# A change to a kernel

A Trainium2 kernel in raw Bass. Each change is traced through the code before it is run; then its result is given, and at the end why.

## The inputs

From the reference program:

~~~python
D_MODEL = 1024
BATCH = 1
SEQ = 512
DEPTH = 1
CHUNK = 64
N_PREV_CHUNKS = 8
BAND_CHUNKS = N_PREV_CHUNKS + 1
N_HEADS = 16
HEAD_DIM = 64
D_ATTN = N_HEADS * HEAD_DIM
D_CONV = D_MODEL
CONV_WIDTH = 3
MAX_REL = 256
D_FF = 4 * D_MODEL
N_BRANCHES = 2
EPS = 1e-6
NEG_INF = -1e30
DEPTH_2 = 2
F32 = jnp.float32
N_MIXERS = 4
GRID_W = 64
MEM_LEN = 256
NORM_EPS = 1e-6
ATT_HEADS = 16
ATT_KV_HEADS = 4
ATT_HEAD_DIM = D_MODEL // ATT_HEADS
ATT_Q_W = ATT_HEADS * ATT_HEAD_DIM
ATT_KV_W = ATT_KV_HEADS * ATT_HEAD_DIM
ROPE_THETA = 10000.0
WINDOW = 128
ATT_BLOCK = 128
NA_ROWS_MAX = 8
NA_COLS = 16
NA_QCOLS = 16
NA_KCOLS = NA_QCOLS + NA_COLS
X_HEADS = 4
X_HEAD_DIM = 128
X_W = X_HEADS * X_HEAD_DIM
HG_KEY_DIM = 128
HG_HEADS = D_MODEL // HG_KEY_DIM
HG_VAL_DIM = D_MODEL // HG_HEADS
HG_W = HG_HEADS * HG_KEY_DIM
HG_CHUNK = 16
SSM_INNER = 2 * D_MODEL
SSM_HEAD_DIM = 64
SSM_HEADS = SSM_INNER // SSM_HEAD_DIM
SSM_GROUPS = 8
SSM_HEADS_PER_GROUP = SSM_HEADS // SSM_GROUPS
def setup_inputs(seed=0):
    out = dict(first_inputs(seed))
    for name, value in second_inputs(seed + 1).items():
        if name != "x":
            out[name + "_2"] = value
    return out
def setup_inputs(seed=0):
    import zlib
    import numpy as np
    out = dict(_drawn_inputs(seed))
    spreads = {}
    factors = {'q_norm_g': 8.0,
     'k_norm_g': 8.0,
     'conv_b': 4.901,
     'b_gate': 8.0,
     'mem_norm_g_2': 4.602,
     'a_sink_2': 8.0,
     'b_lb_logits_2': 60.632,
     'ffn_conv_b_2': 4.283,
     'b_norm_g_2': 8.0}
    for name, (base, spread) in spreads.items():
        noise = np.random.default_rng([zlib.crc32(name.encode()), seed]).standard_normal(out[name].shape)
        drawn = base * np.exp(spread * noise) if base else spread * noise
        out[name] = jnp.asarray(drawn.astype(out[name].dtype))
    for name, factor in factors.items():
        out[name] = (out[name] * factor).astype(out[name].dtype)
    return out
~~~

## The kernel

This version passes the check below. Parts that the changes do not touch are left out, as marked.

~~~python
from contextlib import ExitStack
import numpy as np
import concourse.bass as bass
from concourse import mybir
F32 = mybir.dt.float32
F32R = mybir.dt.float32r
ALU = mybir.AluOpType
ACT = mybir.ActivationFunctionType
P = 128
T = 512
D = 1024
DT = D // P
BLOCKS = T // P
# ... lines 14 to 20 stand in the diff
FF1 = 4 * D
HALF = FF1 // P // 2
AHEAD = 3
P_BUFS = AHEAD + 2
EXT_W = 640
MEM = 256
KV_HEADS = 4
X_HEADS = 4
FF2 = 2816 // P
HG_HEADS, HG_CHUNK = 8, 16
CHUNKS = T // HG_CHUNK
BLOCK_CHUNKS = P // HG_CHUNK
LEAD = {"qkv", "up0", "memkv", "a_in", "a_out", "ffn_in0", "b_in", "b_out", "ffn_in1"}
STAGES = [
    ("qkv", 24, 8), ("conv", 24, 8), ("gate", 16, 8), ("proj", 16, 8), ("out", 8, 8),
    ("up0", HALF, 8), ("down0", 8, HALF), ("up1", HALF, 8), ("down1", 8, HALF),
    ("a_in", 16, 8), ("memkv", 16, 8), ("a_out", 8, 12), ("ffn_in0", 2 * FF2, 8), ("ffn_out0", 8, FF2),
    ("b_in", 44, 8), ("b_out", 8, 12), ("ffn_in1", 2 * FF2, 8), ("ffn_out1", 8, FF2),
# ... lines 39 to 41 left out
for _name, _n in [
    ("norm1_g", 8), ("norm2_g", 8), ("q_g", 1), ("k_g", 1), ("conv_w", 24), ("conv_b", 8), ("b_gate", 16),
    ("norm_g", 64), ("mem_g", 8), ("lb_logits", 32), ("b_norm_g", 8), ("ffn_w", 2 * 3 * FF2), ("ffn_b", 2 * FF2),
# ... lines 45 to 56 left out
CONST_W = _at
# ... lines 58 to 63 left out
class Stage:
    def __init__(self, name, cbs, kt, first_slot, first_cb, prev):
        self.name, self.cbs, self.kt = name, cbs, kt
        self.first_slot, self.first_cb, self.prev = first_slot, first_cb, prev
        self.slots = cbs * kt // SLOT_TILES
# ... lines 69 to 75 stand in the diff
        return self.first_slot + ((c + 1) * self.kt - 1) // SLOT_TILES + 1
    def bank(self, c):
        return (self.first_cb + c) % BANKS
class Order:
    def __init__(self, eng, own):
        self.eng, self.own, self.count, self.last = eng, own, {}, None
    def wait(self):
        if self.last is not None:
            self.eng.wait_ge(*self.last)
    def __call__(self, ins, sem=None):
        sem = self.own if sem is None else sem
# ... lines 87 to 92 left out
class Joined:
    def __init__(self, first, tiles, second):
        self.first, self.tiles, self.second = first, tiles, second
    def __getitem__(self, index):
        _, k, cols = index
        return self.first[:, k, cols] if k < self.tiles else self.second[:, k - self.tiles, cols]
# ... lines 99 to 103 left out
def build(nc, stream, x_in, mem_in, consts_in, rope_in, params_in, masks_in, ext_in, out):
    stages = {}
    slot = cb = 0
    prev = None
    for name, cbs, kt in STAGES:
        prev = stages[name] = Stage(name, cbs, kt, slot, cb, prev)
        slot += prev.slots
        cb += cbs
        assert prev.cbs % BANKS == 0
    n_slots = slot
    assert n_slots % RING == 0
    with ExitStack() as ctx:
        def sem(name):
            return ctx.enter_context(nc.semaphore(name))
        KB = 1024
        base = (nc.sbuf_base + 63) // 64 * 64
# ... lines 120 to 127 stand in the diff
        consts = sb("consts", [CONST_W], 96 * KB)
        at = 96 * KB + -(-4 * CONST_W // 32) * 32
        masks = sb("masks", [MASK_W], at, mybir.dt.uint8)
        at += -(-MASK_W // 32) * 32
        params = sb("params", [PARAM_W], at)
        at += -(-4 * PARAM_W // 32) * 32
        small = {}
        for name, n in [("zero", 1), ("k_g8", 1), ("half_gate_b", 16), ("lower", 16), ("one_less", 16), ("eps_d", 1), ("eps_q", 1),
# ... lines 136 to 139 left out
            small[name] = sb(name, [n], at)
            at += -(-4 * n // 32) * 32
        at = (at + 63) // 64 * 64
        rope = sb("rope", [2, T], at)
        ffn_tmp = sb("ffn_tmp", [2, T], at)
        at += 4 * KB
        rstd_in = sb("rstd_in", [T], at)
        at += 2 * KB
        arena = at
        assert base + arena + 96 * KB <= nc.sbuf_usable_end, (base + arena + 96 * KB, nc.sbuf_usable_end)
        def ar(name, shape, kb, dtype=F32):
            return sb(name, shape, arena + int(kb * KB), dtype)
        square = ar("square", [2, T], 70)
        rms = ar("rms", [T], 74)
# ... lines 154 to 158 left out
        o_lo1 = ar("o_lo1", [DT, T], 0, F32R)
        o_hi1 = ar("o_hi1", [DT, T], 32, F32R)
        y_conv = ar("y_conv", [DT, T], 48)
        y_lo = ar("y_lo", [DT, T], 48, F32R)
        y_hi = ar("y_hi", [DT, T], 16, F32R)
        v_feat = ar("v_feat", [2, T], 64)
        toeplitz = ar("toeplitz", [2, T], 78)
        probs = ar("probs", [P_BUFS, T], 82)
        probs_t = ar("probs_t", [2, T], 92)
# ... lines 168 to 182 left out
        probs2 = ar("probs2", [P_BUFS, T], 56)
        probs2_t = ar("probs2_t", [2, T], 66)
        y_all = sb("y_all", [DT, T], 64 * KB)
        hid_hi = ar("hid_hi", [FF2, T], 0, F32R)
        hid_lo = ar("hid_lo", [FF2, T], 44, F32R)
# ... lines 188 to 210 left out
        acc = [ctx.enter_context(nc.psum_tensor(f"acc{i}", [P, T], F32)) for i in range(BANKS)]
        ps_s = [ctx.enter_context(nc.psum_tensor(f"ps_s{i}", [P, T], F32)) for i in range(2)]
        ps_t = ctx.enter_context(nc.psum_tensor("ps_t", [P, T], F32))
        ps_o = ctx.enter_context(nc.psum_tensor("ps_o", [P, T], F32))
        params_loaded = sem("params_loaded")
        x_loaded = [sem(f"x_loaded{i}") for i in range(X_PARTS)]
        small_in = sem("small_in")
        masks_loaded = sem("masks_loaded")
        rope_loaded = sem("rope_loaded")
# ... lines 220 to 225 stand in the diff
        for s in stages.values():
            s.free = sem(f"free_{s.name}")
        dve_own = sem("dve_own")
        setup_done = sem("setup_done")
        setup_act = sem("setup_act")
        h_ready = sem("h_ready")
        o_ready = sem("o_ready")
        y_ready = sem("y_ready")
        m_ready = sem("m_ready")
        u_ready = sem("u_ready")
        hid_ready = sem("hid_ready")
        x_ready = sem("x_ready")
# ... lines 238 to 282 left out
        units1, units_win, units_x = [], [], [[], []]
        for h in range(HEADS):
# ... lines 285 to 293 left out
            for t in range(BLOCKS):
                lo, hi = max(0, t - 1), min(BLOCKS, t + 2)
                m = CONST_COLS["win_mask"] + (lo - t + 1) * P
                units_win.append(Unit(
                    q=q_win[off:off + HEAD_DIM, h // 2, t * P:(t + 1) * P], k=k_win[off:off + HEAD_DIM, kv // 2, lo * P:hi * P],
                    width=(hi - lo) * P, bias=consts[:, m:m + (hi - lo) * P], scale=1.0, sink=(param("sink", h), small["neg_sink"][:, h:h + 1]),
                    v=[v_win[:, b, kv * HEAD_DIM:(kv + 1) * HEAD_DIM] for b in range(lo, hi)],
                    out_part=off, out_cols=(t * P, (t + 1) * P), last=h % 2 == 1 and t == BLOCKS - 1,
                    dst=o2[:, h // 2, :]))
        for layer in range(2):
            for h in range(X_HEADS):
                for t in range(BLOCKS):
                    units_x[layer].append(Unit(
                        q=xq[:, h, t * P:(t + 1) * P], k=mem_k[layer][:, h, :], width=MEM, bias=small["zero"][:].to_broadcast([P, MEM]),
                        scale=float(P) ** -0.5, sink=None, v=[mem_v[layer][:, b, h * P:(h + 1) * P] for b in range(MEM // P)],
                        out_part=0, out_cols=(t * P, (t + 1) * P), last=t == BLOCKS - 1,
                        dst=o2[:, h + (0 if layer else DT), :]))
        CONV_TILES = stages["conv"].cbs * DT // len(units1)
        conv_turn = lambda c: ((c + 1) * DT - 1) // CONV_TILES + 1
        XQ_FIRST, XQ_TILES = 13, 3
        xq_turn = lambda c: ((c - XQ_FIRST + 1) * DT - 1) // XQ_TILES + 1
        MEM_INPUT = xq_turn(stages["a_in"].cbs - 1)
        MEM_SUMS = MEM_INPUT + DT // 2 + 1
        MEM_LEAD = [MEM_INPUT + 1 + k for k in range(4)] + [MEM_SUMS, MEM_SUMS, MEM_SUMS + 1, MEM_SUMS + 2]
        MEM_FIRST, MEM_TILES = MEM_LEAD[-1] + 2, 3
        mem_turn = lambda c: MEM_FIRST + ((c - BANKS + 1) * DT - 1) // MEM_TILES + 1
        A_OUT_TURNS = [2, 3, 4, 5, 6, 7, 8, 9, 10, 12, 15]
        X_FIRST = len(units_win)
# ... lines 322 to 327 stand in the diff
            sp.dma_start(w_raw[:, 0, :], stream[0]).then_inc(loaded[0], 16)
            sp.dma_start(params[:], params_in).then_inc(params_loaded, 16)
            for i in range(X_PARTS):
                part = slice(i * DT // X_PARTS, (i + 1) * DT // X_PARTS)
                sp.dma_start(x_res[:, part, :], x_in[:, part, :]).then_inc(x_loaded[i], 16)
            sp.dma_start(w_raw[:, 1, :], stream[1]).then_inc(loaded[1], 16)
            sp.dma_start(consts[:], consts_in).then_inc(small_in, 16)
            for s in range(2, RING):
                sp.dma_start(w_raw[:, s, :], stream[s]).then_inc(loaded[s], 16)
# ... lines 337 to 343 stand in the diff
                sp.wait_ge(x_ready, 3 * DT + i + 2)
                sp.dma_start(out[:, i:i + 2, :], x_res[:, i:i + 2, :]).then_inc(stored, 16)
            sp.wait_ge(stored, 16 * DT // 2)
# ... lines 347 to 363 stand in the diff
                for s in range(RING):
                    split(it, s)
        def lagged(cbs, first, upto):
            plan, nxt = {}, 0
            for c in range(first, cbs + 1):
                n_ = min(upto - nxt, upto if c == cbs else min(2, c - nxt))
# ... lines 370 to 373 left out
        def _(pe):
            n = {"sq": 0, "y": 0, "rms": 0, "v": 0, "unit": 0, "o": 0, "h": 0}
            t_free = []
            def take_t(sem_, value):
                if t_free:
                    pe.wait_ge(*t_free[0])
                t_free[:] = [(sem_, value)]
            def three_passes(st, ps, s, t, x_hi, x_lo, k, cols):
                hi, lo = w_hi[:, s, t, :], w_lo[:, s, t, :]
                nc.tensor.matmul(ps, hi, x_hi[:, k, 0:cols], start=(k == 0), stop=False)
                nc.tensor.matmul(ps, hi, x_lo[:, k, 0:cols], start=False, stop=False)
                mm = nc.tensor.matmul(ps, lo, x_hi[:, k, 0:cols], start=False, stop=(k == st.kt - 1))
# ... lines 386 to 406 stand in the diff
                    if k == 0:
                        bank_free(st, c)
                    if tile % SLOT_TILES == 0:
                        pe.wait_ge(split_made, st.first_slot + tile // SLOT_TILES + 1)
                    three_passes(st, acc[st.bank(c)][:, 0:cols], (st.first_slot + tile // SLOT_TILES) % RING,
                                 tile % SLOT_TILES, x_hi, x_lo, k, cols)
            def lead(st, x_hi, x_lo, ready, then=None):
                for k in range(st.kt):
                    ready(k)
                    lead_step(st, k, x_hi, x_lo)
                    if then is not None:
                        then(k)
            def block_tiles(st, first, end, x_hi, x_lo, cols=T):
                for tile in range(first, end):
                    c, k = divmod(tile, st.kt)
                    if k == 0:
                        bank_free(st, c)
                    if tile % SLOT_TILES == 0:
                        pe.wait_ge(split_made, st.first_slot + tile // SLOT_TILES + 1)
                    three_passes(st, acc[st.bank(c)][:, 0:cols], (st.first_slot + tile // SLOT_TILES) % RING,
                                 tile % SLOT_TILES, x_hi, x_lo, k, cols)
            def block_at(st, c, x_hi, x_lo):
                block_tiles(st, c * st.kt, (c + 1) * st.kt, x_hi, x_lo)
            def looped(st, body, x_hi, x_lo, ready=None, then=None):
                if st.lead:
# ... lines 432 to 442 stand in the diff
                if i == 0:
                    n["rms"] += 1
                    take_t(rms_ready, n["rms"])
                pe.wait_ge(sq_ready, n["sq"] + 1)
                nc.tensor.matmul(ps_t[:, 0:cols], ones, sq[:, n["sq"] % sq.shape[1], 0:cols],
                                 start=(i == 0), stop=(i == tiles - 1)).then_inc(sq_used, 1)
                n["sq"] += 1
# ... lines 450 to 452 left out
            def transpose_v(st, c, src, blocks=BLOCKS):
                n["v"] += 1
                take_t(v_ready, n["v"])
                pe.wait_ge(st.free, c + 1)
                for b in range(blocks):
                    mm = nc.tensor.transpose(ps_t[:, b * P:(b + 1) * P], src[:, b * P:(b + 1) * P], const("ident"))
                mm.then_inc(vt_done, 1)
            def rotate(st, i):
                take_t(rope_done, i + 1)
                pe.wait_ge(st.free, i + 1)
                src = q_win[:, i, :] if i < DT else k_win[:, i - DT, :]
                nc.tensor.matmul(ps_t[:], const("rot"), src, start=True, stop=True).then_inc(rope_rot, 1)
            def attention(units, p, p_t, also):
                u0 = n["unit"]
                def scores(i):
                    if i >= len(units):
                        return
                    u = units[i]
                    if u0 + i >= 2:
                        pe.wait_ge(s_used, u0 + i - 1)
                    nc.tensor.matmul(ps_s[(u0 + i) % 2][:, 0:u.width], u.q, u.k, start=True, stop=True).then_inc(s_ready, 1)
                def turn(i):
                    u = units[i]
                    take_t(pt_ready, u0 + i + 1)
                    pe.wait_ge(pn_ready, u0 + i + 1)
                    src = p[:, (u0 + i) % P_BUFS, :]
                    for b in range(u.width // P):
                        mm = nc.tensor.transpose(ps_t[:, b * P:(b + 1) * P], src[:, b * P:(b + 1) * P], const("ident"))
                    mm.then_inc(pt_made, 1)
                def weigh(i):
                    u = units[i]
                    if n["o"]:
                        pe.wait_ge(o_taken, n["o"])
                    pe.wait_ge(pt_ready, u0 + i + 1)
                    rows = u.v[0].shape[1]
                    for b in range(u.width // P):
                        mm = nc.tensor.matmul(ps_o[u.out_part:u.out_part + rows, u.out_cols[0]:u.out_cols[1]], u.v[b],
                                              p_t[:, (u0 + i) % 2, b * P:(b + 1) * P],
                                              start=(b == 0), stop=(b == u.width // P - 1))
                    mm.then_inc(pv_done, 1)
                    if u.last:
                        n["o"] += 1
                for i in range(AHEAD + 1):
                    scores(i)
                for i in range(len(units)):
                    scores(i + AHEAD + 1)
                    turn(i)
                    if i:
                        weigh(i - 1)
                    for work in also.get(i, []):
                        work()
                weigh(len(units) - 1)
                n["unit"] += len(units)
# ... lines 506 to 510 left out
            lead(st, h_hi, h_lo, waits_for(h_ready, 0), first_norm)
            n["h"] += DT
            plan = lagged(st.cbs, BANKS, 2 * DT)
            for c in range(BANKS, st.cbs):
                block_at(st, c, h_hi, h_lo)
# ... lines 516 to 519 left out
            transpose_v(st, st.cbs - 1, v_feat[:, (st.cbs - 1) % 2, :])
            pe.wait_ge(v_ready, n["v"])
            pe.wait_ge(qk_ready, 2 * DT)
            conv_st = stages["conv"]
            attention(units1, probs, probs_t, {
# ... lines 525 to 540 stand in the diff
                       then=input_norm if half == 0 else None)
                looped(stages[f"down{half}"], 4, u_hi, u_lo, ready=waits_for(u_ready, half * HALF))
            n["h"] += DT
            def post_norm():
                n["rms"] += 1
                n["y"] += 1
                take_t(rms_ready, n["rms"])
# ... lines 548 to 554 left out
                nc.tensor.matmul(ps_o[:], const("ones"), normed[:, 1, :], start=True, stop=True).then_inc(y_rstd, 1)
                n["o"] += 1
            def conv_mlp(layer):
                looped(stages[f"ffn_in{layer}"], 4, h_hi, h_lo, ready=waits_for(h_ready, n["h"]), then=input_norm)
                n["h"] += DT
# ... lines 560 to 566 stand in the diff
            def mixer_out(st, x_hi):
                for c in range(BANKS, st.cbs):
                    block_at(st, c, x_hi, o_lo2)
                post_norm()
            st = stages["a_in"]
            lead(st, h_hi, h_lo, waits_for(h_ready, n["h"]), input_norm)
            n["h"] += DT
            plan = lagged(XQ_FIRST, BANKS, 10)
            for c in range(BANKS, XQ_FIRST):
                block_at(st, c, h_hi, h_lo)
# ... lines 577 to 581 left out
            mem_st = stages["memkv"]
# ... lines 583 to 588 left out
            also = {i: [] for i in range(len(units_win) + len(units_x[0]))}
# ... lines 590 to 598 left out
            for i in range((mem_st.cbs - BANKS) * DT // MEM_TILES):
                first = BANKS * DT + MEM_TILES * i
                also[MEM_FIRST + i].append(lambda first=first: block_tiles(mem_st, first, first + MEM_TILES, h_hi, h_lo, MEM))
            def mem_ready():
                pe.wait_ge(stages["a_in"].free, stages["a_in"].cbs)
                pe.wait_ge(mem_st.free, mem_st.cbs)
            also[X_FIRST - AHEAD - 2].append(mem_ready)
            out_st = stages["a_out"]
            def out_lead(k):
                pe.wait_ge(o_ready, DT + k + 1)
# ... lines 609 to 619 left out
            lead(st, h_hi, h_lo, waits_for(h_ready, n["h"]), input_norm)
            n["h"] += DT
            def head_in(h, j):
                if h < HG_HEADS:
                    first = (X_HEADS + 5 * h) * DT
# ... lines 625 to 628 left out
            def out_lead(k):
                pe.wait_ge(o_ready, DT + 12 + k + 1)
                lead_step(stages["b_out"], k, o_hi3, o_lo2)
            first = X_HEADS * DT
            block_tiles(st, first, first + B_IN_TILES, h_hi, h_lo)
            pe.wait_ge(st.free, X_HEADS)
# ... lines 635 to 637 left out
            def head_scores(h, part):
# ... lines 639 to 656 left out
                if part == 0:
                    if h:
                        pe.wait_ge(hg_chain, h)
                    else:
                        pe.wait_ge(s_used, n["unit"])
# ... lines 662 to 679 left out
            def head_updates(h, d):
                bank = ps_s[1 - d]
# ... lines 682 to 684 left out
                for b in range(BLOCKS - 1):
                    src = b + d
# ... lines 687 to 704 left out
            for h in range(HG_HEADS):
# ... lines 706 to 711 left out
                transpose_v(st, X_HEADS + 5 * h + 1, hg_in[h % 2][:, 1, :])
                head_in(h + 1, 2)
                if h:
                    sum_square(0, 1, const("ones"), sq=ffn_tmp[:, 0:1, :])
# ... lines 716 to 729 left out
            out_lead(10)
            head_out(HG_HEADS - 1)
            sum_square(0, 1, const("ones"), sq=ffn_tmp[:, 0:1, :])
            out_lead(11)
            mixer_out(stages["b_out"], o_hi3)
# ... lines 735 to 741 stand in the diff
                    act.wait_ge(sq_used, n["sq"] - bufs + 1)
                nc.scalar.activation(sq[:, n["sq"] % bufs, 0:cols], src, ACT.Square).then_inc(sq_ready, 1)
# ... lines 744 to 749 stand in the diff
                        act.wait_ge(y_sq_used, DT * n["y"] + i - 1)
                    if i < DT - 1:
                        act.wait_ge(st.free, i + 1)
                        src = y_all[:, i, :]
                    else:
                        act.wait_ge(slot_done, st.made(i))
                        src = acc[st.bank(i)][:]
                    nc.scalar.activation(sq[:, i % 2, :], src, ACT.Square).then_inc(y_sq, 1)
                n["y"] += 1
                root(n["y"], 1.0 / D, small["eps_d"][:], BLOCKS, summed=y_sum)
            def root(sums, scale, eps, cols=T, dst=rms, summed=sq_used):
                act.wait_ge(summed, sums)
                if n["rms"]:
# ... lines 763 to 774 stand in the diff
                        return
                    u, b = units[i], (u0 + i) % P_BUFS
                    act.wait_ge(s_used, u0 + i + 1)
                    nc.scalar.activation(p[:, b, 0:u.width], p[:, b, 0:u.width], ACT.Exp, scale=-1.0,
                                         bias=small["neg_max"][:, b:b + 1],
                                         accum_out=small["row_sum"][:, b:b + 1]).then_inc(p_ready, 1)
                    if u.sink is not None:
                        nc.scalar.activation(small["sink_exp"][:, b:b + 1], u.sink[0], ACT.Exp,
                                             bias=small["neg_max"][:, b:b + 1]).then_inc(sink_ready, 1)
                    if u.heads_bias is not None and i >= BLOCKS:
                        load_bias(i + BLOCKS)
                def take(i):
                    u, b = units[i], (u0 + i) % 2
                    act.wait_ge(pt_made, u0 + i + 1)
                    if u0 + i >= 2:
                        act.wait_ge(pv_done, u0 + i - 1)
                    nc.scalar.activation(p_t[:, b, 0:u.width], ps_t[:, 0:u.width], ACT.Copy).then_inc(pt_ready, 1)
                def load_bias(i):
                    if i >= len(units) or not units[i].heads_bias[1]:
                        return
                    h = units[i].heads_bias[0]
                    if h >= 2:
                        act.wait_ge(s_used, u0 + i - BLOCKS)
                    act.dma_start(toeplitz[:, h % 2, :], ext_in[h]).then_inc(bias_in[h % 2], 16)
# ... lines 799 to 858 stand in the diff
            def head_in(h):
                for j in (2, 3):
                    head_act(h, j, ACT.Sigmoid, hg_sig)
                head_act(h, 0, ACT.Silu, hg_silu_q)
                head_act(h - 1, 4, ACT.Silu, hg_silu_g)
            def head_square(h):
                act.wait_ge(hg_o, h + 1)
                squared(ps_o[:], sq=ffn_tmp[:, 0:1, :])
            def head_root():
                root(n["sq"], 1.0 / P, small["eps_v"][:], dst=ffn_tmp[:, 1, :])
            def head_keys(h, d):
                act.wait_ge(hg_ket, 2 * h + d + 1)
                if h:
                    act.wait_ge(hg_u, 2 * h - 1 + d)
# ... lines 873 to 878 stand in the diff
                    nc.scalar.activation(f_, f_, ACT.Ln).then_inc(hg_ln, 1)
                for d, (qd, grow) in enumerate([(hg_qd_f, hg_grow_f), (hg_qd_b, hg_grow_b)]):
                    act.wait_ge(hg_cum, 2 * h + d + 1)
                    b_ = hg_in[h % 2][:, 2 + d, :]
                    nc.scalar.activation(qd[:], b_, ACT.Exp).then_inc(hg_exp, 1)
                    nc.scalar.activation(grow[:], b_, ACT.Exp, scale=-1.0).then_inc(hg_exp, 1)
                for d, way in enumerate("fb"):
                    act.wait_ge(hg_rest, 2 * h + d + 1)
                    end, near, rest = (end_f, end_b)[d][:, 1:CHUNKS + 1], (near_f, near_b)[d][:], hg_in[h % 2][:, 2 + d, :]
# ... lines 888 to 906 stand in the diff
        def _(dve):
            step = Order(dve, dve_own)
            n = {"y": 0, "rms": 0, "v": 0, "unit": 0, "sink": 0}
            def split(src, hi, lo, sem_, gain=None):
                step.wait()
                if gain is None:
                    step(nc.vector.tensor_copy(hi, src))
                    step.wait()
                    step(nc.vector.tensor_tensor(lo, src, f32(hi), ALU.subtract), sem_)
                else:
                    step(nc.vector.tensor_scalar(hi, src, gain, None, ALU.mult))
                    step.wait()
                    step(nc.vector.scalar_tensor_tensor(lo, src, gain, f32(hi), ALU.mult, ALU.subtract), sem_)
            def invert_rms(dst, src=rms, cols=T):
                n["rms"] += 1
                dve.wait_ge(rms_ready, n["rms"])
                step.wait()
                step(nc.vector.reciprocal(dst[:, 0:cols], src[:, 0:cols]), rms_used)
            def layer_input(src, gain, cols=T, tiles=range(DT)):
                for i in tiles:
                    split(src[:, i, 0:cols], h_hi[:, i, 0:cols], h_lo[:, i, 0:cols], h_ready, gain(i))
# ... lines 928 to 945 left out
            def take(st, c, dst):
                dve.wait_ge(slot_done, st.made(c))
# ... lines 948 to 961 left out
            def scaled(st, c, dst, factor=None):
                cols = dst.shape[-1]
                dve.wait_ge(slot_done, st.made(c))
                step.wait()
                src, by = acc[st.bank(c)][:, 0:cols], rstd_in[:, 0:cols]
# ... lines 967 to 980 left out
            def attention(units, p, also):
                u0 = n["unit"]
                def top(i):
                    u, b = units[i], (u0 + i) % P_BUFS
                    dve.wait_ge(s_ready, u0 + i + 1)
                    if u.heads_bias is not None and u.heads_bias[1]:
                        h = u.heads_bias[0]
                        dve.wait_ge(bias_in[h % 2], 16 * (h // 2 + 1))
                        dve.wait_ge(*step(nc.vector.memset(toeplitz[0:CHUNK, h % 2, T - CHUNK:T], NEG)))
                    if u0 + i >= P_BUFS:
                        dve.wait_ge(pt_made, u0 + i - P_BUFS + 1)
                    step(nc.vector.tensor_tensor_reduce(p[:, b, 0:u.width], ps_s[(u0 + i) % 2][:, 0:u.width], u.bias, -u.scale,
                                                        3e38 if u.sink is None else u.sink[1], ALU.add, ALU.min,
                                                        small["neg_max"][:, b:b + 1]), s_used)
                def scale(i):
                    u, b = units[i], (u0 + i) % P_BUFS
                    total = small["row_sum"][:, b:b + 1]
                    dve.wait_ge(p_ready, u0 + i + 1)
                    if u.sink is not None:
                        n["sink"] += 1
                        dve.wait_ge(sink_ready, n["sink"])
                        step(nc.vector.tensor_scalar(total, total, small["sink_exp"][:, b:b + 1], None, ALU.add))
                        step.wait()
                    inverse = step(nc.vector.reciprocal(small["inv_sum"][:, b:b + 1], total))
                    dve.wait_ge(*inverse)
                    step(nc.vector.tensor_scalar(p[:, b, 0:u.width], p[:, b, 0:u.width], small["inv_sum"][:, b:b + 1], None,
                                                 ALU.mult), pn_ready)
                    if i + AHEAD < len(units):
                        top(i + AHEAD)
                def out_of(i):
                    if units[i].last:
                        dve.wait_ge(pv_done, u0 + i + 1)
                        step.wait()
                        step(nc.vector.tensor_copy(units[i].dst, ps_o[:]), o_taken)
                step.wait()
                for i in range(AHEAD):
                    top(i)
                for i in range(len(units)):
                    scale(i)
                    for work in also.get(i, []):
                        work()
                    if i:
                        out_of(i - 1)
                out_of(len(units) - 1)
                n["unit"] += len(units)
# ... lines 1026 to 1079 left out
            def conv(c):
# ... lines 1081 to 1095 left out
            also = {i: [] for i in range(len(units1) + 1)}
# ... lines 1097 to 1109 left out
            for i in range(DT):
                for b in range(2):
                    g = gates[:, DT * b + i, :]
                    dve.wait_ge(slot_done, st.made(2 * i + b))
# ... lines 1114 to 1119 left out
            for i in range(DT):
                dve.wait_ge(slot_done, st.made(i))
# ... lines 1122 to 1126 left out
            for half in range(2):
                st = stages[f"up{half}"]
                for i in range(HALF):
                    t_ = u_tmp[:, i % 2, :]
                    dve.wait_ge(slot_done, st.made(i))
# ... lines 1132 to 1137 left out
                for i in range(DT):
                    dve.wait_ge(slot_done, st.made(i))
                    step.wait()
                    step(nc.vector.tensor_tensor(x_res[:, i, :], acc[st.bank(i)][:], x_res[:, i, :], ALU.add), st.free)
            def conv_mlp(layer, next_gain):
                invert_rms(rstd_in)
                st = stages[f"ffn_in{layer}"]
                def conv(i):
# ... lines 1146 to 1155 left out
                def hidden(i):
                    up, t_ = hid_tmp[:, i, :], ffn_tmp[:, i % 2, :]
                    scaled(st, 2 * i + 1, up)
                    dve.wait_ge(gelu_ready, layer * FF2 + i + 1)
# ... lines 1160 to 1198 left out
            def mem_block(c):
                layer, j = divmod(c, 8)
# ... lines 1201 to 1204 left out
            def mem_tokens(c):
                layer, j = divmod(c, 8)
                if j >= 4:
                    tok_v(mem_v[layer][:, :, (j - 4) * P:(j - 3) * P])
            also = {i: [] for i in range(len(units_win) + len(units_x[0]))}
            for c in range(XQ_FIRST, st.cbs):
                also[xq_turn(c)].append(lambda c=c: scaled(st, c, xq[:, c - 12, :]))
            also[MEM_INPUT].append(lambda: dve.wait_ge(mem_loaded, 16))
# ... lines 1213 to 1292 left out
            def head_levels(h):
                def decayed(dst, src, d, side, level, half, done=None):
                    by = near_of(d, side, level)
                    if half is None:
                        src, dst, by = by_chunk(src), by_chunk(dst), by.unsqueeze(2).to_broadcast([P, CHUNKS, HG_CHUNK])
                    else:
                        m = 2 << level
                        pick = lambda ap: ap.rearrange("p (s x c t) -> p s x c t", x=2, c=m, t=HG_CHUNK)[:, :, half]
                        src = pick(src)
# ... lines 1302 to 1323 left out
            def head_scores(h, part):
                dve.wait_ge(hg_st, 3 * h + part + 1)
                into = [hg_s_f, hg_s_b]
                def keep(d, level, bank, at, done=None):
                    m = MASK_COLS["fb"[d] + str(level)]
                    mask = masks[:, m:m + (P if level == 0 else P // 2)]
                    if level == 0:
                        dst = into[d][:]
                        dims = [P, BLOCKS, P]
                        src = bank[:, at:at + T].rearrange("p (b n) -> p b n", n=P)
                        mask = mask.unsqueeze(1).to_broadcast(dims)
                    else:
# ... lines 1336 to 1338 left out
                        src = bank[:, at:at + T // 2].rearrange("p (b s t) -> p b s t", b=BLOCKS, t=half)
# ... lines 1340 to 1354 left out
            def head_states(h):
                for d, state in enumerate([hg_state_f, hg_state_b]):
# ... lines 1357 to 1359 left out
                    for i in range(BLOCKS - 1):
                        b = BLOCKS - 2 - i if d else i
                        done = hg_chain if d and i == BLOCKS - 2 else None
# ... lines 1363 to 1438 left out
def layout(a):
# ... lines 1440 to 1444 left out
    conv = [win[24 + 8 * part + i] for i in range(DT) for part in (1, 2, 0)]
    proj = [blocks[w][i] for i in range(DT) for w in ("w_attn_proj", "w_conv_proj")]
    perm = [4 * (2 * (s // 8) + s % 2) + (s % 8) // 2 for s in range(HEADS)]
    cols = np.concatenate([np.arange(h * HEAD_DIM, (h + 1) * HEAD_DIM) for h in perm])
    a_in, a_out, b_out = a["a_w_in_2"][0], a["a_w_out_2"][0], a["b_w_out_2"][0]
    a_in = np.concatenate([a_in[:, cols], a_in[:, D:]], 1)
    a_out = np.concatenate([a_out[cols], a_out[D:]], 0)
    b_in = weight_tiles(a["b_w_in_2"][0]).reshape(-1, DT, P, P)
    b_in = [b_in[40 + i] for i in range(X_HEADS)] + [b_in[8 * part + h] for h in range(HG_HEADS) for part in range(5)]
    def ffn_in(layer):
# ... lines 1455 to 1461 left out
    at = 0
    for name, cbs, kt in STAGES:
        if name in LEAD:
            lead = tiles[at:at + BANKS * kt]
# ... lines 1466 to 1489 left out
~~~

## The check

Each version is built for the chip and then run in the instruction-level simulator with its race detector on. The run must end, and the outputs must be finite and agree with the reference within bounds. A version can fail by a data race, a semaphore race, a deadlock, NaN or inf, wrong values, a read of memory that it has not written, or a refusal by the build. The simulator fills memory that was never written with NaN and refuses most reads of bytes that still belong to an earlier tile.

## Change 1, to the kernel above

~~~diff
--- before.py
+++ after.py
@@ -14,7 +14,7 @@
 EPS = 1e-6
 NEG = -1e30
 X_PARTS = 4
-RING = 4
+RING = 6
 SLOT_TILES = 8
 BANKS = 4
 HEADS, HEAD_DIM, CHUNK, MAX_REL = 16, 64, 64, 256
@@ -69,7 +69,7 @@
         self.lead = name in LEAD
         self.free = None
     def made(self, c):
-        if self.lead and isinstance(c, int) and c < BANKS:
+        if self.lead and c < BANKS:
             return self.first_slot + BANKS * self.kt // SLOT_TILES
         if self.kt % SLOT_TILES == 0:
             return c * (self.kt // SLOT_TILES) + self.first_slot + self.kt // SLOT_TILES
@@ -120,8 +120,8 @@
         def sb(name, shape, offset, dtype=F32):
             return nc.alloc_sbuf_tensor_at(name, [P] + list(shape), dtype, offset=base + offset)
         w_raw = sb("w_raw", [RING, D], 0)
-        w_hi = sb("w_hi", [RING, SLOT_TILES, P], 16 * KB, F32R)
-        w_lo = sb("w_lo", [RING, SLOT_TILES, P], 32 * KB, F32R)
+        w_lo = sb("w_lo", [RING, SLOT_TILES, P], 0, F32R)
+        w_hi = sb("w_hi", [RING, SLOT_TILES, P], 24 * KB, F32R)
         x_res = sb("x_res", [DT, T], 48 * KB)
         h_hi = sb("h_hi", [DT, T], 64 * KB, F32R)
         h_lo = sb("h_lo", [DT, T], 80 * KB, F32R)
@@ -220,6 +220,7 @@
         mem_loaded = sem("mem_loaded")
         loaded = [sem(f"loaded{i}") for i in range(RING)]
         bias_in = [sem(f"bias_in{i}") for i in range(2)]
+        zero_made = sem("zero_made")
         hi_made = sem("hi_made")
         split_made = sem("split_made")
         slot_done = sem("slot_done")
@@ -322,6 +323,16 @@
         B_IN_TILES = 3
         HEAD_TILES = [0, 8, 16, 26, 36, 40]
         b_in_turn = lambda j: ((j + 1) * DT - 1) // B_IN_TILES
+        def conv_slots(i):
+            return stages["conv"].first_slot + CONV_TILES * i // SLOT_TILES
+        def win_slots(i):
+            xq_tiles = min(XQ_FIRST * DT + XQ_TILES * i, stages["a_in"].cbs * DT)
+            mem_tiles = BANKS * sum(turn < i for turn in MEM_LEAD) + MEM_TILES * max(0, i - MEM_FIRST)
+            mem_tiles = min(mem_tiles, stages["memkv"].cbs * DT)
+            out_tiles = BANKS * sum(X_FIRST + turn < i for turn in A_OUT_TURNS)
+            return stages["a_in"].first_slot + (xq_tiles + mem_tiles + out_tiles) // SLOT_TILES
+        def b_in_slots(i):
+            return stages["b_in"].first_slot + (X_HEADS * DT + min(B_IN_TILES * (i + 1), 5 * DT)) // SLOT_TILES
         block = ctx.enter_context(nc.Block())
         @block.sync
         def _(sp):
@@ -337,7 +348,7 @@
             sp.dma_start(masks_f32[:], masks_in).then_inc(masks_loaded, 16)
             with sp.Fori(1, n_slots // RING, 1) as it:
                 for s in range(RING):
-                    sp.wait_ge(split_made, it * RING + (s + 1 - RING))
+                    sp.wait_ge(slot_done, it * RING + (s + 1 - RING))
                     sp.dma_start(w_raw[:, s, :], stream[bass.ds(it * RING + s, 1)].rearrange("a p n -> p (a n)"))\
                         .then_inc(loaded[s], 16)
             for i in range(0, DT, 2):
@@ -347,17 +358,13 @@
         @block.gpsimd
         def _(pool):
             def split(it, s):
-                pool.wait_ge(loaded[s], it * 16 + 16)
-                if not isinstance(it, int):
-                    pool.wait_ge(slot_done, it * RING + (s + 1 - RING))
                 raw = w_raw[:, s, :]
                 hi = w_hi[:, s, :, :].rearrange("p t n -> p (t n)")
                 lo = w_lo[:, s, :, :].rearrange("p t n -> p (t n)")
-                nc.gpsimd.tensor_tensor(hi, raw, small["zero"][:].to_broadcast([P, D]), ALU.add).then_inc(hi_made, 1)
-                pool.wait_ge(hi_made, it * RING + (s + 2))
+                pool.wait_ge(hi_made, it * RING + (s + 1))
                 nc.gpsimd.tensor_tensor(lo, raw, f32(hi), ALU.subtract).then_inc(split_made, 1)
-            nc.gpsimd.memset(small["zero"][:], 0.0).then_inc(hi_made, 1)
-            pool.wait_ge(hi_made, 1)
+            nc.gpsimd.memset(small["zero"][:], 0.0).then_inc(zero_made, 1)
+            pool.wait_ge(zero_made, 1)
             for s in range(RING):
                 split(0, s)
             with pool.Fori(1, n_slots // RING, 1) as it:
@@ -386,21 +393,21 @@
                 if t == SLOT_TILES - 1:
                     mm.then_inc(slot_done, 1)
             def bank_free(st, c):
-                if isinstance(c, int) and c < BANKS:
+                if c < BANKS:
                     if st.prev is not None:
                         pe.wait_ge(st.prev.free, st.prev.cbs - BANKS + c + 1)
                 else:
                     pe.wait_ge(st.free, c - (BANKS - 1))
-            def products(st, it, body, j, x_hi, x_lo, cols=T, ready=None):
-                bank_free(st, it * body + j)
+            def products(st, c, x_hi, x_lo, ready=None):
+                bank_free(st, c)
                 for k in range(st.kt):
-                    tile = j * st.kt + k
+                    tile = c * st.kt + k
                     if tile % SLOT_TILES == 0:
-                        pe.wait_ge(split_made, it * (body * st.kt // SLOT_TILES) + (st.first_slot + tile // SLOT_TILES + 1))
+                        pe.wait_ge(split_made, st.first_slot + tile // SLOT_TILES + 1)
                     if ready is not None:
                         ready(k)
-                    three_passes(st, acc[st.bank(j)][:, 0:cols], (st.first_slot + tile // SLOT_TILES) % RING,
-                                 tile % SLOT_TILES, x_hi, x_lo, k, cols)
+                    three_passes(st, acc[st.bank(c)][:], (st.first_slot + tile // SLOT_TILES) % RING,
+                                 tile % SLOT_TILES, x_hi, x_lo, k, T)
             def lead_step(st, k, x_hi, x_lo, cols=T):
                 for c in range(BANKS):
                     tile = k * BANKS + c
@@ -432,11 +439,9 @@
                     lead(st, x_hi, x_lo, ready, then)
                 else:
                     for j in range(body):
-                        products(st, 0, body, j, x_hi, x_lo, T, ready if j == 0 else None)
-                assert body % BANKS == 0 and body * st.kt // SLOT_TILES % RING == 0 and (body == BANKS or not st.lead)
-                with pe.Fori(1, st.cbs // body, 1) as it:
-                    for j in range(body):
-                        products(st, it, body, j, x_hi, x_lo)
+                        products(st, j, x_hi, x_lo, ready if j == 0 else None)
+                for c in range(body, st.cbs):
+                    block_at(st, c, x_hi, x_lo)
             def waits_for(sem_, first):
                 return lambda k: pe.wait_ge(sem_, first + k + 1)
             def sum_square(i, tiles, ones, cols=T, sq=square):
@@ -525,16 +530,11 @@
                 i: [lambda i=i: block_tiles(conv_st, CONV_TILES * i, CONV_TILES * (i + 1), h_hi, h_lo)] for i in range(len(units1))})
             looped(stages["gate"], 4, h_hi, h_lo)
             st = stages["proj"]
-            def proj(it):
-                first = isinstance(it, int)
-                for j in range(4):
-                    if j % 2 == 0:
-                        products(st, it, 4, j, o_hi1, o_lo1, ready=waits_for(o_ready, 0) if first and j == 0 else None)
-                    else:
-                        products(st, it, 4, j, y_hi, y_lo, ready=waits_for(y_ready, 0) if first and j == 1 else None)
-            proj(0)
-            with pe.Fori(1, st.cbs // 4, 1) as it:
-                proj(it)
+            for c in range(st.cbs):
+                if c % 2 == 0:
+                    products(st, c, o_hi1, o_lo1, ready=waits_for(o_ready, 0) if c == 0 else None)
+                else:
+                    products(st, c, y_hi, y_lo, ready=waits_for(y_ready, 0) if c == 1 else None)
             looped(stages["out"], 4, h_hi, h_lo, ready=waits_for(m_ready, 0))
             for half in range(2):
                 looped(stages[f"up{half}"], 4, h_hi, h_lo, ready=waits_for(h_ready, n["h"]),
@@ -560,7 +560,7 @@
                 st = stages[f"ffn_out{layer}"]
                 for c in range(st.cbs):
                     if c == 0:
-                        products(st, 0, st.cbs, 0, hid_hi, hid_lo, ready=waits_for(hid_ready, layer * FF2))
+                        products(st, 0, hid_hi, hid_lo, ready=waits_for(hid_ready, layer * FF2))
                     else:
                         block_at(st, c, hid_hi, hid_lo)
                 post_norm()
@@ -735,7 +735,15 @@
             conv_mlp(1)
         @block.scalar
         def _(act):
-            n = {"sq": 0, "y": 0, "rms": 0, "unit": 0}
+            n = {"sq": 0, "y": 0, "rms": 0, "unit": 0, "slot": 0}
+            def split_to(upto):
+                for slot in range(n["slot"], min(upto, n_slots)):
+                    s = slot % RING
+                    act.wait_ge(loaded[s], 16 * (slot // RING + 1))
+                    nc.scalar.activation(w_hi[:, s, :, :].rearrange("p t n -> p (t n)"), w_raw[:, s, :], ACT.Copy).then_inc(hi_made, 1)
+                    n["slot"] = slot + 1
+            def ahead(done):
+                split_to(done + RING - 2)
             def squared(src, cols=T, sq=square):
                 bufs = sq.shape[1]
                 if n["sq"] >= bufs:
@@ -744,6 +752,7 @@
                 n["sq"] += 1
             def post_norm(st, sq=square):
                 for i in range(DT):
+                    ahead(st.made(i))
                     if i < 2:
                         act.wait_ge(sq_used, n["sq"])
                     else:
@@ -763,12 +772,15 @@
                     act.wait_ge(rms_used, n["rms"])
                 nc.scalar.activation(dst[:, 0:cols], ps_t[:, 0:cols], ACT.Sqrt, scale=scale, bias=eps).then_inc(rms_ready, 1)
                 n["rms"] += 1
-            def norm(src, sem_, first, cols=T, sq=square):
+            def norm(src, sem_, first, cols=T, sq=square, after=None, then=0):
                 for i in range(DT):
+                    if after is not None:
+                        ahead(after.made(i))
                     act.wait_ge(sem_, first + i + 1)
                     squared(src[:, i, 0:cols], cols, sq)
+                ahead(then)
                 root(n["sq"], 1.0 / D, small["eps_d"][:], cols)
-            def attention(units, p, p_t, also):
+            def attention(units, p, p_t, slots, also):
                 u0 = n["unit"]
                 def exps(i):
                     if i >= len(units):
@@ -799,60 +811,68 @@
                 if units[0].heads_bias is not None:
                     load_bias(0)
                     load_bias(BLOCKS)
+                ahead(slots(0))
                 for i in range(AHEAD):
                     exps(i)
                 for i in range(len(units)):
+                    ahead(slots(i))
                     take(i)
                     exps(i + AHEAD)
                     if i in also:
                         also[i]()
                 n["unit"] += len(units)
+            split_to(1)
             act.wait_ge(setup_done, 1)
             for i in range(DT):
                 act.wait_ge(x_loaded[X_PARTS * i // DT], 16)
                 squared(x_res[:, i, :])
+            split_to(3)
             root(DT, 1.0 / D, small["eps_d"][:])
             st = stages["qkv"]
             for c in range(2 * DT + 1):
                 if c < 2 * DT:
+                    ahead(st.made(c))
                     act.wait_ge(st.free, c + 1)
                     squared(qk[:, c, :])
                 if c:
                     root(DT + c, 1.0, small["eps_q"][:])
             act.wait_ge(setup_done, 2)
             nc.scalar.activation(small["lb_exp"][:], small["lb_exp"][:], ACT.Exp).then_inc(setup_act, 1)
-            attention(units1, probs, probs_t, {})
+            attention(units1, probs, probs_t, conv_slots, {})
             for c in range(2 * DT):
+                ahead(stages["gate"].made(c))
                 act.wait_ge(stages["gate"].free, c + 1)
                 nc.scalar.activation(gates[:, c, :], gates[:, c, :], ACT.Tanh, scale=0.5,
                                      bias=small["half_gate_b"][:, c:c + 1]).then_inc(gate_ready, 1)
-            norm(x_res, stages["out"].free, 0)
+            norm(x_res, stages["out"].free, 0, after=stages["out"], then=stages["up0"].first_slot + 3)
             act.dma_start(mem[:], mem_in).then_inc(mem_loaded, 16)
             act.wait_ge(y_ready, DT)
             act.dma_start(rope[:], rope_in).then_inc(rope_loaded, 16)
             def gelus(layer):
                 for i in range(FF2):
+                    ahead(stages[f"ffn_in{layer}"].made(2 * i))
                     act.wait_ge(conv_ready, layer * FF2 + i + 1)
                     t_ = ffn_tmp[:, i % 2, :]
                     nc.scalar.activation(t_, t_, ACT.Gelu_apprx_tanh).then_inc(gelu_ready, 1)
-            norm(x_res, stages["down1"].free, 0)
+            norm(x_res, stages["down1"].free, 0, after=stages["down1"], then=stages["a_in"].first_slot + 3)
             def mem_squares(tiles):
                 for i in tiles:
                     act.wait_ge(h_ready, 3 * DT + i + 1)
                     squared(mem[:, i, :], MEM, mem)
             also = {MEM_INPUT + 1 + i // 2: lambda i=i: mem_squares([i, i + 1]) for i in range(0, DT, 2)}
             also[MEM_SUMS] = lambda: root(n["sq"], 1.0 / D, small["eps_d"][:], MEM)
-            attention(units_win + units_x[0], probs2, probs2_t, also)
+            attention(units_win + units_x[0], probs2, probs2_t, win_slots, also)
             post_norm(stages["a_out"])
-            norm(x_res, x_ready, 0)
+            norm(x_res, x_ready, 0, then=stages["ffn_in0"].first_slot + 3)
             gelus(0)
             post_norm(stages["ffn_out0"], sq=ffn_tmp)
-            norm(x_res, x_ready, DT)
-            attention(units_x[1], probs2, probs2_t, {})
+            norm(x_res, x_ready, DT, then=stages["b_in"].first_slot + 3)
+            attention(units_x[1], probs2, probs2_t, b_in_slots, {})
             st = stages["b_in"]
             v0 = DT + 8 + 2
             def head_act(h, j, func, done):
                 if 0 <= h < HG_HEADS:
+                    ahead(st.made(X_HEADS + 5 * h + j))
                     act.wait_ge(st.free, X_HEADS + 5 * h + j + 1)
                     t_ = hg_in[h % 2][:, j, :]
                     nc.scalar.activation(t_, t_, func).then_inc(done, 1)
@@ -873,6 +893,7 @@
                 nc.scalar.activation([hg_ke_f, hg_ke_b][d][:].rearrange("p b n -> p (b n)"), ps_t[:], ACT.Copy).then_inc(hg_ke, 1)
             head_in(0)
             for h in range(HG_HEADS):
+                at = st.first_slot + X_HEADS + 5 * (h + 1)
                 for d in range(2):
                     act.wait_ge(hg_f, 2 * h + d + 1)
                     f_ = hg_in[h % 2][:, 2 + d, :]
@@ -888,19 +909,23 @@
                     nc.scalar.activation(small["decay_" + way][:], end, ACT.Exp)
                     nc.scalar.activation(near, near, ACT.Exp)
                     nc.scalar.activation(rest, rest, ACT.Exp).then_inc(hg_rest_exp, 1)
+                ahead(at + 2)
                 if h:
                     head_square(h - 1)
                 act.wait_ge(vt_done, v0 + h + 1)
                 nc.scalar.activation(hg_v[:].rearrange("p b n -> p (b n)"), ps_t[:], ACT.Copy).then_inc(v_ready, 1)
+                ahead(at + 3)
                 if h:
                     head_root()
                 head_keys(h, 0)
                 head_in(h + 1)
+                ahead(at + 4)
                 head_keys(h, 1)
+            ahead(at + 5)
             head_square(HG_HEADS - 1)
             head_root()
             post_norm(stages["b_out"])
-            norm(x_res, x_ready, 2 * DT)
+            norm(x_res, x_ready, 2 * DT, then=stages["ffn_in1"].first_slot + 3)
             gelus(1)
             post_norm(stages["ffn_out1"], sq=ffn_tmp)
         @block.vector
~~~

### Trace

1. Hunks in order.
   - RING goes from 4 to 6.
   - `made` drops its int test.
   - `w_lo` moves to offset 0, the same bytes as `w_raw`, and `w_hi` moves to 24 KB.
   - Semaphore `zero_made` is added.
   - The helpers `conv_slots`, `win_slots` and `b_in_slots` are added.
   - SP refills wait on `slot_done` instead of `split_made`.
   - Pool keeps only the subtraction and waits on `hi_made`.
   - PE's Fori loops are unrolled, with new `products` arguments.
   - ACT gains `split_to`, which writes `w_hi` and increments `hi_made`, and `ahead`. Calls to them are placed through norm, attention, gates, gelus, post_norm and the b_in heads.

2. Space. One slot is 1024 × 4 = 4 KB, so six slots are 24 KB. `w_raw`/`w_lo` cover 0..24 KB, `w_hi` covers 24..48 KB, and `x_res` starts at 48 KB as before. There is no overlap apart from the intended alias.

3. Does `assert n_slots % RING == 0` still hold? The slots per stage are 24, 24, 16, 16, 8, 16, 16, 16, 16, 16, 16, 12, 44, 22, 44, 12, 44, 22. The running sums are 48, 64, 80, 88, 104, 120, 136, 152, 168, 184, 196, 240, 262, 306, 318, 362, 384. Since 384 = 64 × 6, the assertion holds.

4. Is the in-place ring ordered?
   - For slot 6·it+s, SP waits for `slot_done` >= 6·it+s-5. That is the count after PE's last matmul on the slot six earlier, so `w_lo` is free when the DMA lands. At it=1, s=0 the value is 1; at it=63, s=5 it is 378.
   - ACT waits `loaded[s]` >= 16·(slot//6+1), so its `w_hi` write also follows that matmul.
   - Pool waits `hi_made` >= 6·it+s+1, which ACT raises on completion of its read of raw and write of hi. Pool's subtraction then overwrites raw with lo, element onto the same element.
   - Each `loaded[s]` has one load outstanding, because the next one needs the slot consumed.

   No race stands here.

5. Who writes `small["zero"]` before the cross-attention reads it? Pool's memset does. Pool waits on `zero_made` before any split, and `split_made` leads to PE and from there to DVE, so that read is ordered. The ACT operands are SBUF in and SBUF out with a Copy, and the Trainium skill says copy appears in every table set.

6. The larger alteration is that splitting now stands in ACT's program order. `ahead(done)` calls `split_to(done + 4)`, so slots below done+4 become available. PE can then stall on a split that lies behind an ACT wait. Each ACT wait therefore needs this question: does PE need a slot not yet split in order to satisfy it?

7. Start and qkv. `split_to(1)` precedes the eight x squares, which wait on `sq_used`. If `first_norm` performed one sum per lead step, square 4 would need sum 2 after `lead_step(2)`, whose tile 8 needs slot 1. The body of `first_norm` is left out, so this place stays open. In the qkv loop, `made(c)` for c<4 is 4, which gives 8 slots. Square 2 needs sum 0, which `lagged` can place at block 4, slot 4, and that slot is supplied. At c=8, made is 9 and 13 slots are supplied.

8. First attention. `conv_slots(i)` is first + 3i//8, and `ahead` adds four. `take(i)` needs `pt_made` of turn i, which PE reaches after conv group i-1, ending at tile 3i-1. At i=0 four conv slots exist. At i=30 the group ends in slot first+11 and supply reaches slot first+14. At i=63 the group ends in slot first+23 and supply reaches beyond the stage. Supply is sufficient.

9. Gates. `ahead(gate.made(c))` runs before waiting for `free` c+1. At c=15 it calls split_to(gate.first+16+4), which is slots below proj.first+4. No call before the next norm goes further.

10. The norm after "out" is `norm(x_res, stages["out"].free, 0, after=stages["out"], then=...)`. Let F = out.first_slot = 80. "out" is not in LEAD and kt is 8, so made(i) = F+i+1.
    - i=0: split_to(85), that is slots 68..84. Proj can drain because its splits are issued inside this call. Then ACT waits for out.free >= 1 and squares tile 0.
    - i=1: split_to(86), out.free >= 2, square 1.
    - i=2: split_to(87), so the last split slot is 86. ACT waits for out.free >= 3, which blocks 0..2 give, then enters `squared`.

11. What does `squared` wait for there? `square` is `ar("square", [2, T], 70)`, allocated as [128, 2, 512], so bufs = 2. The squares so far are 8 for x and 16 for qk. ACT's `root(DT + c)` confirms this, reaching 24 sums at c=16. At i=2, n["sq"] = 26 and the wait is `sq_used` >= 26-2+1 = 25. That is the first sum of this norm.

12. When can PE issue the 25th sum? `sq_used` is raised in `sum_square`. After qkv, PE runs attention, gate, proj, then `looped(stages["out"], 4, h_hi, h_lo, ready=waits_for(m_ready, 0))`, which has no `then`. The next call is up0 with `then=input_norm`, and `lead` calls `then(k)` only after `lead_step(k)`. The body of `input_norm` is left out, but whatever it contains, it cannot run before all of "out" has been issued.

13. Can PE finish "out"? `looped` runs products for j=0..3 and block_at for c=4..7. Block 7 begins at tile 56, which is slot F+7 = 87, and PE executes `pe.wait_ge(split_made, st.first_slot + 56 // 8 + 1)`, value 88. Pool raises `split_made` to 88 only after `hi_made` reaches 88. ACT raises that only in a split_to with upto >= 88, which is the `ahead` at i=3. ACT has 87 splits issued and is blocked at i=2.

14. The cycle is ACT square 2 -> `sq_used` 25 -> PE's up0 lead -> PE "out" block 7 -> `split_made` 88 -> Pool -> `hi_made` 88 -> ACT at i=3. Could slack elsewhere break it? The ring has room, since slot 87 needs only `slot_done` >= 82, so memory is not what is missing. `ahead(then)` comes after the tile loop. ACT's queue is in order and no other engine raises `hi_made`. DVE frees banks as PE produces them and cannot supply a split. The old Pool code split independently of ACT, so this dependence is new.

15. Remaining places, briefly. The norm after down1 has the same shape: made(2) = first+6, supply is first+10 of 16 slots, and the sum comes only in a_in's lead. The norms on `x_ready` follow a post_norm whose last `ahead` supplies four slots, all of the next lead; they are not needed for the verdict. PE's unrolled banks (first_cb + c) % 4 agree with the old indices, because `body` was a multiple of 4.

16. Weighing. The ring alias, divisibility and space close. The ACT/PE/Pool cycle at the norm after "out" is certain on every schedule, because all its members stand in fixed program order. If `first_norm` also stalls, the kind of failure is the same and only earlier. Forecast: the run stops with engines waiting on each other.

Verdict before the run: it deadlocks (chance of passing: 5 in 100).

### Result

The version deadlocked.

~~~text
DeadlockException: Deadlock detected!
simulate(): machine quiescent with 46 timeline(s) still parked — deadlock:
  core 0 I-13151: parked on SemWait { wait: SyncWait { sync_type: semaphore, id: 150, ant_name: Some("sq_used"), wait_mode: sem_ge_imm, wait_value: Some(3), wait_reg: None }, receive_overhead_ns: 8 }
  core 0 I-15696: parked on SemWait { wait: SyncWait { sync_type: semaphore, id: 156, ant_name: Some("rms_ready"), wait_mode: sem_ge_imm, wait_value: Some(1), wait_reg: None }, receive_overhead_ns: 11 }
  core 0 I-20864: parked on SemWait { wait: SyncWait { sync_type: semaphore, id: 120, ant_name: Some("slot_done"), wait_mode: sem_ge_reg, wait_value: None, wait_reg: Some("SP_tmp_179") }, receive_overhead_ns: 0 }
  core 0 I-245: parked on SemWait { wait: SyncWait { sync_type: semaphore, id: 118, ant_name: Some("hi_made"), wait_mode: sem_ge_imm, wait_value: Some(2), wait_reg: None }, receive_overhead_ns: 35 }
  core 0 I-323: parked on SemWait { wait: SyncWait { sync_type: semaphore, id: 119, ant_name: Some("split_made"), wait_mode: sem_ge_imm, wait_value: Some(2), wait_reg: None }, receive_overhead_ns: 29 }
[cut]
~~~

## Trying a fix

ACT waits for `sq_used` 3, Pool for `hi_made` 2 and PE for `split_made` 2. This is the start that step 7 left open: `split_to(1)` supplies only slot 0, ending at lead tile 7, and the fifth x square needs three sums. `first_norm`, left out, likely makes one sum per lead step, so the third follows tile 8, in slot 1. `split_to(3)` comes too late and still omits slot 3, which the lead needs. Four slots must precede the squares. Steps 10-14 hold for "out". `norm(after=...)` must supply the whole stage and the next lead before its squares. `post_norm` may slip likewise: square 2 wants `y_sq_used`, likely raised after every block; a_out reaches 194 of 196, ffn_out0 253 of 262. The message is cut.

~~~diff
--- before.py
+++ after.py
@@ -753,5 +753,5 @@
             def post_norm(st, sq=square):
                 for i in range(DT):
-                    ahead(st.made(i))
+                    ahead(st.made(DT - 1))
                     if i < 2:
                         act.wait_ge(sq_used, n["sq"])
@@ -776,5 +776,5 @@
                 for i in range(DT):
                     if after is not None:
-                        ahead(after.made(i))
+                        ahead(after.made(DT - 1))
                     act.wait_ge(sem_, first + i + 1)
                     squared(src[:, i, 0:cols], cols, sq)
@@ -822,10 +822,9 @@
                         also[i]()
                 n["unit"] += len(units)
-            split_to(1)
+            split_to(BANKS)
             act.wait_ge(setup_done, 1)
             for i in range(DT):
                 act.wait_ge(x_loaded[X_PARTS * i // DT], 16)
                 squared(x_res[:, i, :])
-            split_to(3)
             root(DT, 1.0 / D, small["eps_d"][:])
             st = stages["qkv"]
~~~

The first four loads wait for nothing, so the qkv lead can finish. `made(DT - 1)` plus four covers the stage and the next four slots; the last of them needs `slot_done` two short of the stage's end, which PE reaches without the pending squares. For "out" these are 92 and 86. The risk lies in left-out waits: `setup_done` 2 with only 20 slots split, and the placing of the b_out lead steps in the last head. The repair probably passes. Chance of passing: 77 in 100.

The patched version deadlocked.

~~~text
DeadlockException: Deadlock detected!
simulate(): machine quiescent with 7 timeline(s) still parked — deadlock:
  Core 0: DVE waits for ACT, ACT waits for SP, SP waits for PE, PE waits for DVE.
  The program has branches, so an instruction said to be still to come may never run.
  Core 0: DVE is stuck at I-18300 (EventSemaphore, just before kernel.py:982): y_sq (Sem151) is 0 and must be >= 1. ACT I-14589 (Activation, kernel.py:766) would add 1, but comes 2 instructions after I-14586, where ACT is stuck; 31 more instructions would add to it.
  Core 0: ACT is stuck at I-14586 (Activation, kernel.py:743): loaded1 (Sem110) is 528 and must be >= 544. SP I-188 (DMACopy, kernel.py:352) adds 16 on each pass of its loop, and SP is stuck in that loop at I-20864.
[cut]
~~~

### A second try, on top of the first

The start and both `norm(after=...)` cycles are gone; the first patch overreached in `post_norm`. ACT lacks `loaded1` 544, the 34th load: slot 33·6+1 = 199. Its refill needs `slot_done` 194, so slot 193 of a_out, which starts at 184. Slot 193 holds tiles 72..79, in block 6, and `bank_free` asks `st.free` 3 there. DVE waits for `y_sq` 1, likely in its left-out lines before freeing a third bank. That first square stands behind `ahead(st.made(DT - 1))`. The line set this off by running at i=0. A repair can keep the small `made(i)` supply for squares 0 and 1, and give the whole stage before square 2, the first to wait for a new `y_sq_used`. All four `post_norm` calls share the line. The message is cut.

~~~diff
--- before.py
+++ after.py
@@ -753,5 +753,5 @@
             def post_norm(st, sq=square):
                 for i in range(DT):
-                    ahead(st.made(DT - 1))
+                    ahead(st.made(i if i < 2 else DT - 1))
                     if i < 2:
                         act.wait_ge(sq_used, n["sq"])
~~~

Squares 0 and 1 now need only slots up to 193 in a_out, whose refill asks `slot_done` 188. With both issued, DVE can likely free four banks, as block 7 requires, so the supply to 200 at i=2 can complete. In ffn_out0 the supplies are 247, 250, then 266. The remaining risk is a later place not yet reached, chiefly the b_in heads, where `ahead(at + 3)` relies on left-out positions of the b_out lead steps. Chance of passing: 76 in 100.

The patched version passed the check.

The run passed; the patched version was not run on a chip. It cures the start and both norms, but over-orders: four slots precede every x square though square 4 needs slot 1, and no run shows `post_norm` needs `DT - 1`. "likely raised after every block" guessed at left-out lines, as "one sum per lead step" did. "Four slots must precede the squares" is false: slots 2 and 3 could follow inside the loop. "Must supply the whole stage and the next lead before its squares" is too strict as well: in the norm after "out", squares 0 and 1 wait for `sq_used` 23 and 24, which earlier sums already give, so the larger supply could wait until square 2. The last line alone separates the second deadlock from the pass; no hunk of the first patch was tested alone.

## Why change 1 failed

The deciding rule comes from the code: ACT runs its instructions in order and alone raises `hi_made`, so a split placed behind a wait cannot feed what that wait needs. Before the change Pool made both `w_hi` and `w_lo`, independent of ACT.

The first try's run adds the reverse rule. A split also waits for its refill, so one placed too early in `post_norm` waits for PE blocks whose banks DVE frees only after the square behind that split.

Either semaphore cycle would hang a chip as well (not run).

The trace in hindsight. The forecast was right. The reported deadlock, however, is the startup one that step 7 named and left open; steps 10 to 14 decided the trace on a later one. The result settles step 7's doubt, which rested on the left-out `first_norm`.

The later cycle recounts correctly, but it was not run, since startup stops first. The patched version does not have it: `ahead(after.made(DT - 1))` splits slots up to 91 before the first square of that norm. The down1 norm takes the same form.

The first try's forecast that PE reaches the refill count "without the pending squares" was false in `post_norm`: its run stopped there, with DVE waiting for the first `y_sq`.

To carry over. When a producer step moves into another engine's in-order stream, check at each wait of that engine, the first loop included, that everything the awaited engine needs has already been issued. Check also that the step's own waits, such as a refill, need nothing that stands behind it. Count double-buffer waits such as `sq_used` with real values.
